# A change to a kernel

A Trainium2 kernel in raw Bass. Each change is traced through the code before it is run; then its result is given, and at the end why.

## The inputs

From the reference program:

~~~python
D_MODEL = 2048
BATCH = 1
SEQ = 256
DEPTH = 1
DEC_BATCH = 1
DEC_SEQ = 32
PAST_LEN = 128
CHUNK = 64
D_CONV = 1024
CONV_WIDTH = 31
N_HEADS = 16
N_KV_HEADS = 4
HEAD_DIM = 64
GROUP = N_HEADS // N_KV_HEADS
D_ATTN = N_HEADS * HEAD_DIM
KV_DIM = N_KV_HEADS * HEAD_DIM
D_MIX = D_CONV + D_ATTN
IN_COLS = 2 * D_CONV + D_ATTN + 2 * KV_DIM
ROT_DIM = HEAD_DIM // 4
ROPE_THETA = 500000.0
WINDOW = 128
WINDOW_CHUNKS = WINDOW // CHUNK
N_MEM = 256
MEM_HEADS = 4
MEM_HEAD_DIM = 128
D_MEM = MEM_HEADS * MEM_HEAD_DIM
PEER_HEADS = 8
N_KEYS = 128
N_EXPERTS = N_KEYS * N_KEYS
PEER_DK = 256
PEER_TOPK = 16
PEER_BLOCK = 256
EPS = 1e-6
NEG = -1e30
kernel_name = "hymba_conformer_swa_peer_stream_step"
~~~

The reference program's inputs, by name, type and shape:

~~~text
x_prompt: float32 [1, 256, 2048]
x_sample: float32 [1, 32, 2048]
mem_prompt: float32 [1, 256, 2048]
cache_conv: float32 [1, 1, 30, 1024]
cache_swa_k: float32 [1, 1, 128, 4, 64]
cache_swa_v: float32 [1, 1, 128, 4, 64]
cache_mem_k: float32 [1, 1, 256, 4, 128]
cache_mem_v: float32 [1, 1, 256, 4, 128]
norm_mix_g: float32 [1, 2048]
w_in: float32 [1, 2048, 3584]
conv_dw_w: float32 [1, 31, 1024]
conv_dw_b: float32 [1, 1024]
conv_ln_g: float32 [1, 1024]
conv_ln_b: float32 [1, 1024]
swa_sinks: float32 [1, 16]
w_out: float32 [1, 2048, 2048]
norm_cross_g: float32 [1, 2048]
norm_mem_g: float32 [1, 2048]
w_cq: float32 [1, 2048, 512]
w_ck: float32 [1, 2048, 512]
w_cv: float32 [1, 2048, 512]
w_co: float32 [1, 512, 2048]
norm_ffn_g: float32 [1, 2048]
peer_wq: float32 [1, 2048, 2048]
peer_subkeys: float32 [1, 8, 2, 128, 128]
peer_u: float32 [1, 16384, 2048]
peer_v: float32 [1, 16384, 2048]
norm_final_g: float32 [2048]
~~~

## The kernel

This version passes the check below. Parts that the changes do not touch are left out, as marked.

~~~python
from contextlib import ExitStack, contextmanager
import concourse.bass as bass
import numpy as np
from concourse import mybir
F32 = mybir.dt.float32
F32R = mybir.dt.float32r
U32 = mybir.dt.uint32
ALU = mybir.AluOpType
ACT = mybir.ActivationFunctionType
AX = mybir.AxisListType
ds = bass.ds
P = 128
D = 2048
DT = D // P
NP_, NS = 256, 32
N = NP_ + NS
MEM = 256
CONV = 1024
CT = CONV // P
TAPS = 31
HIST = TAPS - 1
XW = HIST + NP_ + HIST + NS
YW = XW - HIST
S0 = HIST + NP_
HD = 64
CHUNK = 64
# ... lines 27 to 35 left out
GLU0, VKQ0, MEM0, OUT0, CQ0, CO0, PQ0, U0, V0 = 0, 16, 28, 36, 52, 56, 60, 76, 204
SLOTS = V0 + 128
RAW = 4
AHEAD = 2
MEM_K0, MEM_STEP = 0, 4
MEM_PARTS = 8 * DT // MEM_STEP
MEM_TWICE = 12
CONV_VKQ = 3
LN_K0 = 6
SILU_K = {13: (0, 4), 15: (4, 8)}
# ... lines 46 to 51 stand in the diff
CO_NEXT = {8: 2, 11: 3}
NA = 32
NU = NP_ - NA
UNITS, HEADS = 18, 8
GROUP = P // NA
GROUPS = HEADS // GROUP
# ... lines 58 to 70 left out
EXP = {n + 1: p for n, p in TOP.items()}
GATES = {n + 2: p for n, p in TOP.items()}
# ... lines 73 to 80 left out
A_CHUNK = 4
# ... lines 82 to 92 left out
C_ID, C_ONE, C_IOTA, C_ROT, C_COS, C_SIN, C_TOK = 0, 128, 256, 384, 512, 800, 1088
# ... lines 94 to 102 left out
        self.eng, self.sem, self.n, self.it = eng, sem, 0, 0
    def done(self, ins, by=1):
        ins.then_inc(self.sem, by)
        self.n += by
    def wait(self, back=0):
        self.eng.wait_ge(self.sem, self.it + self.n - back)
# ... lines 109 to 115 left out
def swa_units():
    units = []
    for g in range(4):
        lo, t0 = HD * (g % 2), 4 * (g // 2)
        for c in range(4):
            k0, k1 = max(0, c - 2) * CHUNK, (c + 1) * CHUNK
# ... lines 122 to 127 left out
        units.append(dict(kind="sample", g=g, lo=lo, t0=t0, q0=NP_, nq=NS, subs=1, rows=P, nk=WINDOW + NS,
                          pieces=[(0, P, 5), (P, NS, 4)], sink=8 + g))
    return units
def build(nc, dr):
    swa = swa_units()
    ctx = ExitStack()
    with ctx:
        def sb(where, name, shape, dt=F32):
            return where.enter_context(nc.sbuf_tensor(name, shape, dt))
        def sem(name):
            return ctx.enter_context(nc.semaphore(name))
# ... lines 139 to 151 left out
        with ExitStack() as o:
            raw = sb(o, "raw", [P, RAW, DT, P])
        wl = sb(ctx, "wl", [P, RAW, DT, P], F32R)
        with ExitStack() as o:
            memsq, memT = sb(o, "memsq", [P, DT, MEM]), sb(o, "memT", [P, DT, MEM])
# ... lines 157 to 168 left out
        with e:
# ... lines 170 to 181 left out
            with ExitStack() as o:
                kvT = sb(o, "kvT", [P, 4, N])
# ... lines 184 to 188 left out
            with ExitStack() as o:
                sb(o, "over_B", [P, 2 * DT * N])
                with ExitStack() as o1:
                    xg = sb(o1, "xg", [P, DT, N])
# ... lines 193 to 254 left out
        with v:
            sb(v, "over_ring", [P, 3 * D])
            hin, hin_a = sb(v, "hin", [P, BLK, NU]), sb(v, "hin_a", [P, BLK, NA])
            gin = sb(v, "gin", [P, BLK, NP_])
            ah = sb(v, "ah", [P, 2, BLK, NP_], F32R)
            sb(v, "over_hbg", [P, 64])
            al = sb(v, "al", [P, 2, BLK, NP_], F32R)
        acc = ctx.enter_context(nc.psum_tensor("acc", [P, 4, 512], F32))
        mis = ctx.enter_context(nc.psum_tensor("mis", [P, 4, 512], F32))
        ident, ones, iota = cst[:, C_ID:C_ID + P], cst[:, C_ONE:C_ONE + P], cst[:, C_IOTA:C_IOTA + P]
# ... lines 265 to 267 left out
        banks = [[tile[:, c, :] for c in range(DC)] for tile in (acc, mis)]
        spare = hT[:].rearrange("p a n -> p (a n)")
        part3, sres = spare[0:NS, 0:D], spare[0:NS, D:2 * D]
        ssq, sroot, srstd, stmp = sqt[:, 0:16], sqt[:, 16:20], sqt[:, 20:24], sqt[:, 24:28]
        def bcast(ap, n, axis):
            return ap.unsqueeze(axis).broadcast_to(list(ap.shape[:axis]) + [n] + list(ap.shape[axis:]))
        const_in, par_in = sem("const_in"), sem("par_in")
# ... lines 275 to 281 stand in the diff
        split_hi, split_lo = sem("split_hi"), sem("split_lo")
        sq_done, sq_used = sem("sq_done"), sem("sq_used")
        stat_done, root_done, rstd_done = sem("stat_done"), sem("root_done"), sem("rstd_done")
        pool_own, dve_own = sem("pool_own"), sem("dve_own")
        gate_done, sig_done, sgr_done = sem("gate_done"), sem("sig_done"), sem("sgr_done")
        hist_in, cache_in, conv_dve = sem("hist_in"), sem("cache_in"), sem("conv_dve")
        hist_zero, eps_ready, early_out, top_ready = sem("hist_zero"), sem("eps_ready"), sem("early_out"), sem("top_ready")
        vt_done, vt_out = sem("vt_done"), sem("vt_out")
        rot_done, rope_done = sem("rot_done"), sem("rope_done")
# ... lines 291 to 323 left out
        def swa_scores(k, un):
            lo, t0, g = un["lo"], un["t0"], un["g"]
            rows = slice(lo, lo + HD)
            if un["kind"] == "prompt":
                k0, nk = un["keys"]
# ... lines 329 to 334 left out
        def swa_value(un, j, n):
            a, ln, tile = un["pieces"][n]
            return (mis[un["lo"]:un["lo"] + HD, 3, P * j:P * j + P], vtok[0:ln, tile, HD * un["g"]:HD * un["g"] + HD],
                    probT[0:ln, 2 * n + j, :])
        def swa_result(un):
            rows, t = slice(un["lo"], un["lo"] + HD), 8 + un["t0"]
            src = mis[rows, 3, 0:4 * un["nq"]].rearrange("p (t q) -> p t q", t=4)
            at = (rows, slice(t, t + 4), slice(un["q0"], un["q0"] + un["nq"]))
# ... lines 343 to 347 left out
        SWA = dict(units=swa, sems=sw, scores=swa_scores, value=swa_value, result=swa_result, scale=HD ** -0.5)
        block = ctx.enter_context(nc.Block())
        @block.sync
        def _(sp):
            sp.dma_start(par[:], dr["par"]).then_inc(par_in, 16)
            for n in range(4):
                sp.dma_start(hT[:, 4 * n:4 * n + 4, :], dr["xT"][:, 4 * n:4 * n + 4, :]).then_inc(x_in[n], 16)
                if n == 0:
                    sp.dma_start(raw[:, 0], dr["w_mix"][0]).then_inc(raw_in[0], 16)
            sp.dma_start(raw[:, 1], dr["w_mix"][1]).then_inc(raw_in[1], 16)
            sp.dma_start(cst[:], dr["cst"]).then_inc(const_in, 16)
            for s in range(2, RAW):
                sp.dma_start(raw[:, s], dr["w_mix"][s]).then_inc(raw_in[s], 16)
            def stream(name, base, start, n_iters):
                with sp.Fori(start, n_iters) as i:
                    for s in range(4):
                        sp.wait_ge(slot_used, slot_no(base, i, s) - RAW + 1)
                        sp.dma_start(raw[:, s], dr[name][4 * i + s]).then_inc(raw_in[s], 16)
            stream("w_mix", GLU0, 1, 5)
            sp.wait_ge(slot_used, VKQ0)
# ... lines 368 to 372 left out
            for b in range(NBLK):
                if b % 4 == 0:
                    sp.wait_ge(slot_used, MEM0 + b // 4 + 1)
                    s = b // 4
                    sp.dma_start(raw[:, s], dr["w_mem"][4 + s]).then_inc(raw_in[s], 16)
# ... lines 378 to 391 left out
            for n in range(120, 128):
                sp.wait_ge(slot_used, U0 + n - RAW + 1)
                sp.dma_start(raw[:, n % 4], dr["u"][n]).then_inc(raw_in[n % 4], 16)
# ... lines 395 to 408 left out
            def v_iteration(i, last):
                for s in range(16):
                    b = 2 * i + s // 8
                    sp.wait_ge(slot_used, slot_no(V0, i, s, 16) - RAW + 1)
                    sp.dma_start(raw[:, s % 4], dr["v"][16 * i + s]).then_inc(raw_in[s % 4], 16)
# ... lines 414 to 429 left out
            sp.wait_ge(slot_used, V0)
# ... lines 431 to 440 left out
        def _(act):
            def hi_next(base, i, s, stride=4):
                n = s + AHEAD
                act.wait_ge(raw_in[n % 4], 16 * (base // 4 + (stride // 4) * i + n // 4 + 1))
                act.activation(wh[:, n % 4], raw[:, n % 4], ACT.Copy).then_inc(hi_done, 1)
            def split(dst, src, gain):
                act.activation(dst, src, ACT.Copy, scale=gain).then_inc(split_hi, 1)
            def one(ap):
                return ap.rearrange("p a n -> p (a n)")
            def norm_root(n, src, which, count, cols=N):
                act.wait_ge(which, count)
                if n:
                    act.wait_ge(rstd_done, n)
                act.activation(root[:, 0:cols], src[:, 0:cols], ACT.Sqrt, bias=eps[:, 0:1], scale=1.0 / D).then_inc(root_done, 1)
            act.wait_ge(par_in, 16)
            for t in range(DT):
                if t % 4 == 0:
                    act.wait_ge(x_in[t // 4], 16)
                if t == 4:
                    act.wait_ge(raw_in[0], 16)
                    act.activation(wh[:, 0], raw[:, 0], ACT.Copy).then_inc(hi_done, 1)
                split(xh[:, t, :], hT[:, t, :], par[:, Q_GMIX + t:Q_GMIX + t + 1])
            act.wait_ge(raw_in[1], 16)
            act.activation(wh[:, 1], raw[:, 1], ACT.Copy).then_inc(hi_done, 1)
            def glu_iteration(i, first=False, last=False):
                for s in range(4):
                    if not (last and s >= 4 - AHEAD):
                        hi_next(GLU0, i, s)
                    if last:
                        for t in range(4 * s, 4 * s + 4):
                            act.activation(xg[:, t, :], hT[:, t, :], ACT.Copy, scale=par[:, Q_GMIX + t:Q_GMIX + t + 1]).then_inc(xg_ready, 1)
                    if first and s == 0:
                        act.wait_ge(eps_ready, 1)
                        norm_root(0, mis[:, 2], sq_used, 8)
# ... lines 475 to 481 left out
            act.wait_ge(lo_done, VKQ0)
            act.sem_inc(hi_done, OUT0 - VKQ0)
            for n in range(4):
                at = slice(4 * n, 4 * n + 4)
                act.wait_ge(mem_in[n], 16)
                act.activation(memsq[:, at, :], memT[:, at, :], ACT.Square).then_inc(mem_sq, 1)
                act.wait_ge(mem_sq, n + 1)
# ... lines 489 to 499 stand in the diff
                    if k in hooks:
                        hooks[k]()
                    if 0 <= k - 3 < n:
                        un = units[k - 3]
                        act.wait_ge(S["turned"], k - 2)
                        if k >= 4:
                            act.wait_ge(S["value"], k - 3)
                        R = un["rows"]
                        for m, (a, ln, _) in enumerate(un["pieces"]):
                            last = act.activation(probT[0:ln, 2 * m:2 * m + un["subs"], 0:R],
                                                  mis[0:ln, 2, 256 * m:256 * m + P * un["subs"]].rearrange("p (j r) -> p j r", r=P)[:, :, 0:R], ACT.Copy)
                        last.then_inc(S["turnout"], 1)
                    if 0 <= k - 4 < n:
                        act.wait_ge(S["value"], k - 3)
                        dh, _, src = A["result"](units[k - 4])
                        act.activation(dh, src, ACT.Copy).then_inc(S["valhi"], 1)
                    if k < n:
                        un, r = units[k], k % 2
                        R = un["rows"]
                        act.wait_ge(S["negmax"], k + 1)
                        if k >= 3:
                            act.wait_ge(S["turned"], k - 2)
                        for j in range(un["subs"]):
                            last = act.activation(prob[0:R, k % 3, 256 * j:256 * j + un["nk"]], mis[0:R, r, 256 * j:256 * j + un["nk"]], ACT.Exp,
                                                  bias=small[0:R, r, 2 + j:3 + j], scale=A["scale"], accum_out=small[0:R, r, 6 + j:7 + j])
                        if A is SWA:
                            last = act.activation(small[:, r, 8:8 + un["subs"]], small[:, r, 4:4 + un["subs"]], ACT.Exp)
                        last.then_inc(S["prob"], 1)
            def ln_squares():
# ... lines 529 to 533 left out
            def ln_rootf():
                act.wait_ge(ln_var, 1)
                act.activation(root[:], acc[:, 1, 0:N], ACT.Sqrt, bias=eps[:, 0:1], scale=1.0 / CONV).then_inc(ln_root, 1)
            def conv_silu(t0, t1):
                act.wait_ge(ln_scaled, 1)
                for t in range(t0, t1):
                    act.activation(y[:, t, :], y[:, t, :], ACT.Silu, bias=par[:, Q_LB + t:Q_LB + t + 1],
                                   scale=par[:, Q_LG + t:Q_LG + t + 1]).then_inc(silu_done, 1)
            def conv_hi(t0, t1):
# ... lines 543 to 553 stand in the diff
                act.activation(mvtok[:, :, 2 * P * h:2 * P * h + 2 * P], mis[:, h, :].rearrange("p (m c) -> p m c", m=2),
                               ACT.Copy).then_inc(vt_out, 1)
            act.wait_ge(split_lo, DT + CT)
            act.wait_ge(slot_used, OUT0)
            act.wait_ge(early_out, 16 * 7)
            with act.Fori(0, 4) as i:
                for s in range(4):
                    hi_next(OUT0, i, s)
                    act.wait_ge(acc_free, slot_no(OUT0, i, s) + 5)
                    split(one(bh[:, ds(4 * i + s, 1), :]), one(hT[:, ds(4 * i + s, 1), :]), par[:, ds(Q_GCROSS + 4 * i + s, 1)])
            def cross_exp(h):
# ... lines 565 to 568 left out
                for t, (rows, src) in enumerate(((P, mis[:, 0, 0:MEM]), (P, mis[:, 0, MEM:2 * MEM]), (NS, sample_bank(h)[0:NS, 0:MEM]))):
                    last = act.activation(cprob[0:rows, r, MEM * t:MEM * t + MEM], src, ACT.Exp, bias=small[0:rows, r, 3 + t:4 + t],
                                          scale=P ** -0.5, accum_out=small[0:rows, r, 6 + t:7 + t])
                last.then_inc(cr["prob"], 1)
            def cross_turnout(h):
# ... lines 574 to 576 left out
                act.activation(probT[:].rearrange("p a b -> p (a b)"), mis[:, 2, :], ACT.Copy)
                act.activation(probS[:].rearrange("p a b -> p (a b)"), sample_bank(h)[:, MEM:MEM + 2 * NS], ACT.Copy).then_inc(cr["turnout"], 1)
            def cross_hi(h):
                act.wait_ge(cr["value"], h + 1)
                act.activation(ch[:, h, :], mis[:, 3, 0:N], ACT.Copy).then_inc(cr["valhi"], 1)
# ... lines 582 to 626 left out
            def normal_hi():
                for j in range(DT):
                    if j % 4 == 0:
# ... lines 630 to 632 left out
                        else:
                            act.wait_ge(slot_used, U0)
                    split(xuh[:, j, :], xn[:, j, 0:NU], par[:, Q_GFFN + j:Q_GFFN + j + 1])
            def pq_scores(i, s):
# ... lines 637 to 640 left out
                act.activation(stok[rows, SAMPLE_UNIT + h // 4, s % 2, :], mis[rows, s % 2, 2 * P:3 * P], ACT.Copy).then_inc(pq_out, 1)
# ... lines 642 to 651 left out
            def gelu_of(it_before):
                act.wait_ge(acc_free, slot_no(U0, it_before, 3) + 5)
# ... lines 654 to 667 left out
            def half_evac(q):
                act.wait_ge(slot_used, U0 + 2 * q + 2)
                if q >= 2:
                    act.wait_ge(acc_free, U0 + 2 * q + 2)
                c = 2 * (q % 2)
                act.activation(hsum[:, q % 2], acc[:, c:c + 2, NU:2 * NU], ACT.Copy).then_inc(half_out, 1)
            act.sem_inc(gelu_done, 1)
            def row_evac(to, c, count):
                if c == 0:
                    act.wait_ge(xrow_turned, count)
                act.activation(to[:, 512 * c:512 * c + 512], mis[:, c, :], ACT.Copy).then_inc(xrow_out, 1)
            def hst_evac(s):
                if s == 0:
                    act.wait_ge(hst_turned, 1)
                act.activation(hst[0:NS, 512 * s:512 * s + 512], mis[0:NS, s, :], ACT.Copy).then_inc(hst_copied, 1)
            def four_times(count):
                act.wait_ge(xs_ready, count)
                act.activation(xs4[:], bcast(xs[:], P // NS, 2), ACT.Copy).then_inc(xs4_ready, 1)
            def gelu_a(c):
                at = slice(A_CHUNK * c, A_CHUNK * c + A_CHUNK)
                act.wait_ge(dot_a_done, A_CHUNK * c + A_CHUNK)
                act.activation(hs_a[:, 1, at], hs_a[:, 0, at], ACT.Gelu).then_inc(gelu_a_done, 1)
# ... lines 690 to 715 left out
            def act_hi(b, r):
                act.wait_ge(prod_done, b + 1)
                act.activation(ah[:, r], gin[:], ACT.Copy).then_inc(ah_done, 1)
# ... lines 719 to 746 left out
            act.wait_ge(slot_used, V0)
# ... lines 748 to 755 left out
        def _(dve):
            own = Own(dve, dve_own)
            def lo_next(base, i, s, stride=4):
                n = s + AHEAD
                dve.wait_ge(hi_done, slot_no(base, i, s, stride) + AHEAD + 1)
                dve.tensor_tensor(wl[:, n % 4], raw[:, n % 4], wh[:, n % 4].bitcast(F32), ALU.subtract).then_inc(lo_done, 1)
            def slot_ready(base, i, s, stride=4):
                dve.wait_ge(slot_used, slot_no(base, i, s, stride) + 1)
# ... lines 764 to 768 left out
            def norm_recip(n, src, cols=N):
                r, t = rstd[:, RSTD[n], 0:cols], root[:, 0:cols]
                dve.wait_ge(root_done, n + 1)
                own.done(dve.reciprocal(r, t))
                own.wait(0)
                own.done(dve.tensor_scalar(t, src[:, 0:cols], 1.0 / D, EPS, ALU.mult, ALU.add))
                for _ in range(2):
                    own.wait(0)
                    own.done(dve.tensor_tensor(t, t, r, ALU.mult))
                own.wait(0)
                own.done(dve.tensor_scalar(t, t, -0.5, 1.5, ALU.mult, ALU.add))
                own.wait(0)
                dve.tensor_tensor(r, r, t, ALU.mult).then_inc(rstd_done, 1)
                dve.wait_ge(rstd_done, n + 1)
            dve.sem_inc(acc_free, 4)
# ... lines 784 to 786 left out
            for t in range(DT):
                if t == 4:
                    dve.wait_ge(hi_done, 1)
                    dve.tensor_tensor(wl[:, 0], raw[:, 0], wh[:, 0].bitcast(F32), ALU.subtract).then_inc(lo_done, 1)
                split(xl[:, t, :], hT[:, t, :], par[:, Q_GMIX + t:Q_GMIX + t + 1], xh[:, t, :], t + 1)
            dve.wait_ge(hi_done, 2)
            dve.tensor_tensor(wl[:, 1], raw[:, 1], wh[:, 1].bitcast(F32), ALU.subtract).then_inc(lo_done, 1)
            def conv(ct, first, n0, n1):
                for n in range(n0, n1):
                    a = n % 2
                    if n == 31:
                        own.wait(0)
                        dve.tensor_tensor(one(y[:, ds(ct, 1), 0:NP_]), cacc[:, 0, 0:NP_], cacc[:, 1, 0:NP_], ALU.add)
                        dve.tensor_tensor(one(y[:, ds(ct, 1), NP_:N]), cacc[:, 0, S0:YW], cacc[:, 1, S0:YW], ALU.add).then_inc(conv_dve, 1)
# ... lines 801 to 813 left out
            def glu_iteration(i, with_conv, first=False, last=False):
                for s in range(4):
# ... lines 816 to 820 left out
                    if s % 2 == 0:
                        if not (first and s == 0):
                            dve.wait_ge(sig_done, 2 * i + s // 2)
                        dve.tensor_tensor(gsb[:, 0, :], acc[:, s, 0:N], rstd[:, 1, :], ALU.mult).then_inc(gate_done, 1)
                        dve.wait_ge(gate_done, 2 * i + s // 2 + 1)
                        dve.sem_inc(acc_free, 1)
                    else:
                        dve.wait_ge(sgr_done, 2 * i + s // 2 + 1)
                        ct = 2 * i + s // 2
                        dve.tensor_tensor(one(glu[:, ds(ct, 1), HIST:HIST + NP_]), acc[:, s, 0:NP_], gsb[:, 2, 0:NP_], ALU.mult)
                        dve.tensor_tensor(one(glu[:, ds(ct, 1), HIST + S0:XW]), acc[:, s, NP_:N], gsb[:, 2, NP_:N], ALU.mult).then_inc(acc_free, 1)
# ... lines 832 to 835 left out
            dve.wait_ge(acc_free, GLU0 + 8)
# ... lines 837 to 839 left out
            for i in (2, 3):
                dve.wait_ge(acc_free, GLU0 + 4 + 4 * i)
                glu_iteration(i, True, last=i == 3)
            dve.sem_inc(lo_done, OUT0 - VKQ0)
            dve.wait_ge(acc_free, VKQ0 + 4)
            def vkq(n):
                s = n % 4
                slot_ready(VKQ0, 0, n)
                if n < 4:
                    dve.tensor_tensor(kvT[:, s, :], acc[:, s, 0:N], rstd[:, 1, :], ALU.mult).then_inc(acc_free, 1)
                else:
# ... lines 851 to 865 stand in the diff
                ops = [bank[:, 0:N], sin, cos, sqt[:]]
                parts = [[kvT[:, 2 + j, :]] + ops] if j < 2 else list(q_parts(j - 2, *ops))
                dve.wait_ge(rot_done, n + 1)
                if n:
                    dve.wait_ge(rope_done, n)
                for x, other, sn, cs, tmp in parts:
                    own.done(dve.tensor_tensor(tmp, other, sn, ALU.mult))
                    own.done(dve.tensor_tensor(x, x, cs, ALU.mult))
                own.wait(0)
# ... lines 875 to 882 stand in the diff
                    if k in hooks:
                        hooks[k]()
                    if 0 <= k - 4 < n:
                        dve.wait_ge(S["valhi"], k - 3)
                        dh, dl, src = A["result"](units[k - 4])
                        dve.tensor_tensor(dl, src, dh.bitcast(F32), ALU.subtract).then_inc(S["vallo"], 1)
                    if k < n:
                        un, r = units[k], k % 2
                        R, m = un["rows"], un["subs"]
                        dve.wait_ge(S["score"], k + 1)
                        if k >= 2:
                            dve.wait_ge(S["prob"], k - 1)
                            dve.wait_ge(S["norm"], k - 1)
                        src = mis[0:R, r, :].rearrange("p (j c) -> p j c", j=2)[:, 0:m, 0:un["nk"]]
                        own.done(dve.tensor_reduce(small[0:R, r, 0:m], src, AX.X, ALU.max))
                        own.wait(0)
                        if A is SWA:
                            c = un["sink"]
                            own.done(dve.scalar_tensor_tensor(small[:, r, 2:2 + m], small[:, r, 0:m], -A["scale"], negsink[:, c:c + m], ALU.mult, ALU.min))
                            own.wait(0)
                            dve.tensor_tensor(small[:, r, 4:4 + m], small[:, r, 2:2 + m], sinks[:, c:c + m], ALU.add).then_inc(S["negmax"], 1)
                        else:
                            dve.tensor_scalar(small[0:R, r, 2:2 + m], small[0:R, r, 0:m], -A["scale"], None, ALU.mult).then_inc(S["negmax"], 1)
                    if 0 <= k - 1 < n:
                        un, r = units[k - 1], (k - 1) % 2
                        R, m = un["rows"], un["subs"]
                        dve.wait_ge(S["prob"], k)
                        tot = small[0:R, r, 6:6 + m]
                        if A is SWA:
                            own.done(dve.tensor_tensor(tot, tot, small[0:R, r, 8:8 + m], ALU.add))
                            own.wait(0)
                        own.done(dve.reciprocal(small[0:R, r, 10:10 + m], tot))
                        own.wait(0)
                        for j in range(m):
                            p = prob[0:R, (k - 1) % 3, 256 * j:256 * j + un["nk"]]
                            last = dve.tensor_scalar(p, p, small[0:R, r, 10 + j:11 + j], None, ALU.mult)
                        last.then_inc(S["norm"], 1)
            def ln_center():
                dve.wait_ge(ln_stat, 1)
                dve.tensor_scalar(sqt[:], acc[:, 0, 0:N], 1.0 / CONV, None, ALU.mult).then_inc(ln_mean, 1)
                dve.wait_ge(ln_mean, 1)
                dve.tensor_tensor(y[:], y[:], bcast(sqt[:], CT, 1), ALU.subtract).then_inc(ln_mean, 1)
            def ln_scale():
# ... lines 926 to 929 left out
                dve.tensor_tensor(y[:], y[:], bcast(sqsum[:], CT, 1), ALU.mult).then_inc(ln_scaled, 1)
            def conv_lo(t0, t1):
                for t in range(t0, t1):
                    dve.wait_ge(split_hi, DT + t + 1)
                    dve.tensor_tensor(xl[:, t, :], y[:, t, :], xh[:, t, :].bitcast(F32), ALU.subtract).then_inc(split_lo, 1)
            dve.wait_ge(rope_done, ROPE_EARLY)
# ... lines 936 to 943 stand in the diff
                if k - 1 in CONV_HI_K:
                    conv_lo(*CONV_HI_K[k - 1])
            def mem_evac(m):
                slot_ready(MEM0, 0, m)
                dve.tensor_tensor(mkvT[:, m, :], acc[:, 2 + m % 2, 0:MEM], rstd[:, 0, 0:MEM], ALU.mult).then_inc(acc_free, 1)
            def out_lo(n):
                lo_next(OUT0, 0, n - AHEAD)
            steps = {k: lambda k=k: early(k) for k in range(MEM_K0 + 21)}
            attention(SWA, {**steps, LN_K0 + 1: lambda: (ln_center(), early(LN_K0 + 1)), LN_K0 + 6: lambda: (ln_scale(), early(LN_K0 + 6)),
                            21: lambda: out_lo(0), 23: lambda: out_lo(1)})
            with dve.Fori(0, 4) as i:
                for s in range(4):
# ... lines 956 to 958 left out
                    dve.tensor_tensor(t, t, acc[:, s, 0:N], ALU.add).then_inc(acc_free, 1)
                    dve.wait_ge(acc_free, slot_no(OUT0, i, s) + 5)
                    split(one(bl[:, ds(4 * i + s, 1), :]), t, par[:, ds(Q_GCROSS + 4 * i + s, 1)],
                          one(bh[:, ds(4 * i + s, 1), :]), DT + CT + 4 * i + s + 1)
            def cross_query(h):
                slot_ready(CQ0, 0, h)
                dve.tensor_tensor(qcT[:, h, :], acc[:, h, 0:N], rstd[:, 0, :], ALU.mult).then_inc(acc_free, 1)
# ... lines 966 to 986 left out
            def co_sum(m):
# ... lines 988 to 991 left out
                dve.tensor_tensor(hT[:, m, :], hT[:, m, :], co_bank(m), ALU.add).then_inc(co_free, 1)
# ... lines 993 to 1019 left out
            for m in range(DT):
                co_sum(m)
                if 8 <= m < 12:
                    dve.wait_ge(co_free, m + 1)
                    dve.sem_inc(acc_free, 1)
# ... lines 1025 to 1029 left out
            def pq(i, first):
                for s in range(4):
# ... lines 1032 to 1042 left out
                    dve.tensor_tensor(qp[:, s % 2, :], acc[:, s, 0:N], rstd[:, 1, :], ALU.mult).then_inc(acc_free, 1)
# ... lines 1044 to 1089 left out
            def u_evac(q):
# ... lines 1091 to 1095 left out
                dve.tensor_tensor(hbg[:, c:c + 2, :], acc[:, c:c + 2, 0:NU], hsum[:, q % 2], ALU.add).then_inc(acc_free, 2)
# ... lines 1097 to 1108 left out
            def sample_picks():
                dve.scalar_tensor_tensor(eidx[:].rearrange("p (a r) -> p a r", a=2), gij[:, 1, SAMPLE_UNIT:UNITS, :], float(NKEYS),
                                         gij[:, 2, SAMPLE_UNIT:UNITS, :], ALU.mult, ALU.add).then_inc(eidx_ready, 1)
                own.wait(0)
                own.done(dve.tensor_copy(gsp[:].rearrange("p (a r) -> p a r", a=2), gij[:, 0, SAMPLE_UNIT:UNITS, :]))
            def head_cells(pair):
# ... lines 1115 to 1124 left out
                dve.scalar_tensor_tensor(cell[:, t, h:h + 2], blk[:], float((P - 1) * BLK * NP_), cellf[:], ALU.mult, ALU.add).then_inc(cells_ready, 1)
                if t == 1:
                    own.done(dve.tensor_copy(own_rows[:, 0, h:h + 2], expert[:, t, h:h + 2]))
                    own.wait(0)
                    dve.tensor_scalar(own_rows[:, 1, h:h + 2], expert[:, t, h:h + 2], float(NA), cst[:, C_TOK + 2:C_TOK + 3],
                                      ALU.mult, ALU.add).then_inc(own_ready, 1)
# ... lines 1131 to 1227 left out
            def product(b):
                dve.wait_ge(hg_in, 80 * (b + 1))
                dve.tensor_tensor(gin[:, :, 0:NU], hin[:], gin[:, :, 0:NU], ALU.mult)
                dve.tensor_tensor(gin[:, :, NU:NP_], hin_a[:], gin[:, :, NU:NP_], ALU.mult).then_inc(prod_done, 1)
# ... lines 1232 to 1236 left out
            def pick_add(g):
# ... lines 1238 to 1245 left out
                dve.scalar_tensor_tensor(xrow[:], ring[:, g % 2, :], asp[:, g:g + 1], xrow[:], ALU.mult, ALU.add).then_inc(vsum_done, 1)
            def sample_sum(n):
# ... lines 1248 to 1254 left out
                if n < 4:
                    other = (sres, ring[0:NS, 0, :], ring[0:NS, 1, :], part3)[n]
                    dve.tensor_tensor(xrow[0:NS, :], xrow[0:NS, :], other, ALU.add).then_inc(part_sum, 1)
# ... lines 1258 to 1303 left out
            for n, t in enumerate((1, 0)):
                dve.wait_ge(fin_sq, DC * n + DC)
                dve.tensor_reduce(ssq[:, 12 + t:13 + t], ssq[:, DC * t:DC * t + DC], AX.X, ALU.add).then_inc(fin_sum, 1)
                dve.wait_ge(fin_sum, n + 1)
                final_rstd(t, P)
                for c in range(DC):
                    at = slice(512 * c, 512 * c + 512)
                    dve.scalar_tensor_tensor(yout[:, t, at], banks[t][c], srstd[:, t:t + 1], gfb[:, at], ALU.mult, ALU.mult).then_inc(y_ready, 1)
        @block.tensor
        def _(pe):
# ... lines 1314 to 1325 left out
            def slot(base, i, s, mh, ml, cols=N, before=None, stride=4, freed=None):
                g = slot_no(base, i, s, stride)
                pe.wait_ge(lo_done, g + 1)
                pe.wait_ge(acc_free, g + 1)
                product(acc[:, s % 4, 0:cols], (s % 4, lambda j: j), lambda j: mh[:, j, 0:cols], lambda j: ml[:, j, 0:cols],
                        DT, before, freed).then_inc(slot_used, 1)
            def u_slot(i, s, first=False):
                g = slot_no(U0, i, s)
                pe.wait_ge(lo_done, g + 1)
                pe.wait_ge(acc_free, g + 1)
                for j in range(DT):
                    if first:
                        pe.wait_ge(split_lo, 3 * DT + CT + j + 1)
                    pe.matmul(acc[:, s, 0:2 * NU], wh[:, s, j, :], xu[:, j, 0:2 * NU], start=(j == 0), stop=False)
                    ins = pe.matmul(acc[:, s, 0:NU], wl[:, s, j, :], xuh[:, j, :], start=False, stop=(j == DT - 1))
                ins.then_inc(slot_used, 1)
            def squares(n0, bank, cols):
                for c in range(8):
                    n = n0 + c
                    pe.wait_ge(sq_done, n + 1)
                    for j in range(2):
                        ins = pe.matmul(mis[:, bank, 0:cols], ones, sqb[:, n % 2, j, 0:cols], start=(c == 0 and j == 0), stop=(c == 7 and j == 1))
                    ins.then_inc(sq_used, 1)
            slot(GLU0, 0, 0, xh, xl, before=lambda j: pe.wait_ge(split_lo, j + 1))
            pe.wait_ge(const_in, 16)
            squares(0, 2, N)
            for s in range(1, 4):
                slot(GLU0, 0, s, xh, xl)
# ... lines 1354 to 1380 stand in the diff
                if j < 2:
                    ins = pe.matmul(bank[:, 0:N], rotm, kvT[:, 2 + j, :], start=True, stop=True)
                else:
# ... lines 1384 to 1405 stand in the diff
                    for f in fill.get(k, ()):
                        f()
                    if 0 <= k - 2 < n:
                        un, r = units[k - 2], (k - 2) % 3
                        R = un["rows"]
                        pe.wait_ge(S["norm"], k - 1)
                        if k >= 3:
                            pe.wait_ge(S["turnout"], k - 2)
                        for m, (a, ln, _) in enumerate(un["pieces"]):
                            for j in range(un["subs"]):
                                ins = pe.transpose(mis[0:ln, 2, 256 * m + P * j:256 * m + P * j + R],
                                                   prob[0:R, r, 256 * j + a:256 * j + a + ln], ident[0:R, 0:R])
                        ins.then_inc(S["turned"], 1)
                    if 0 <= k - 3 < n:
                        un = units[k - 3]
                        pe.wait_ge(S["turnout"], k - 2)
                        if k >= 4:
                            pe.wait_ge(S["vallo"], k - 3)
                        np_ = len(un["pieces"])
                        for j in range(un["subs"]):
                            for m in range(np_):
                                out, vals, pt = A["value"](un, j, m)
# ... lines 1428 to 1434 stand in the diff
                pe.wait_ge(ln_added, 2)
# ... lines 1436 to 1444 stand in the diff
                    pe.wait_ge(acc_free, MEM0 + m + 3)
                for j in range(MEM_STEP * part, MEM_STEP * part + MEM_STEP):
                    if m == 0 and j % 4 == 0:
                        pe.wait_ge(mem_ready, j // 4 + 1)
                    ins = pe.matmul(acc[:, 2 + m % 2, 0:MEM], raw[:, m % 4, j, :], memT[:, j, :], start=(j == 0), stop=(j == DT - 1))
                if part == 3:
                    ins.then_inc(slot_used, 1)
            fill = {k: [lambda k=k: turn(ROPE_EARLY + k)] for k in range(10 - ROPE_EARLY)}
            for n in range(MEM_PARTS):
                fill.setdefault(MEM_K0 + mem_step(n), []).append(lambda n=n: mem_part(n // 4, n % 4))
            attention(SWA, {LN_K0 - 1: lambda: pe.wait_ge(rope_done, 10), LN_K0: ln_sum, LN_K0 + 4: ln_varf}, fill)
            pe.wait_ge(acc_free, OUT0 + 4)
            for h in range(2):
                for m in range(2):
                    for j in range(2):
                        ins = pe.transpose(mis[:, h, 256 * m + P * j:256 * m + P * j + P], mkvT[:, 4 + 2 * h + j, P * m:P * m + P], ident)
                ins.then_inc(vt_done, 1)
            pe.wait_ge(split_lo, DT + CT)
# ... lines 1463 to 1466 left out
            def total(bank):
                pe.matmul(mis[:, bank, 0:N], ones, sqsum[:], start=True, stop=True).then_inc(stat_done, 1)
            def cross_scores(h):
                pe.wait_ge(acc_free, CQ0 + h + 5)
                if h == 0:
                    pe.wait_ge(vt_out, 6)
# ... lines 1473 to 1477 left out
                pe.matmul(sample_bank(h)[0:NS, 0:MEM], qcT[:, h, NP_:N], smkT[:, h, :], start=True, stop=True).then_inc(cr["score"], 1)
# ... lines 1479 to 1501 left out
            def co_part(m, heads):
# ... lines 1503 to 1508 left out
                if heads[-1] == MH - 1:
                    ins.then_inc(co_done if m % 4 < 3 else slot_used, 1)
            def in_query0(j):
                pe.wait_ge(split_lo, DT + CT + j + 1)
# ... lines 1513 to 1560 left out
            def normed(j):
                pe.wait_ge(split_lo, 2 * DT + CT + j + 1)
# ... lines 1563 to 1575 left out
            def scores(i, s, first):
                pe.wait_ge(acc_free, slot_no(PQ0, i, s) + 5)
# ... lines 1578 to 1584 left out
                pe.matmul(mis[rows, s % 2, 2 * P:3 * P], qp[:, s % 2, NP_:N], keys, start=True, stop=True).then_inc(pq_score, 1)
# ... lines 1586 to 1617 left out
            def residual():
                pe.wait_ge(hst_copied, 4)
                for t in (1, 0):
                    for d in range(DT):
                        if t == 0 and d % 4 == 0:
                            pe.wait_ge(acc_free, V0 + 1 + d // 4)
# ... lines 1624 to 1627 left out
            def v_iteration(i, last=False):
                for s in range(16):
# ... lines 1630 to 1650 left out
                    ins.then_inc(slot_used, 1)
# ... lines 1652 to 1656 left out
        def _(pool):
# ... lines 1658 to 1670 left out
            with pool.Fori(0, 4) as i:
                for s in range(2):
                    n = 2 * i + s
                    pool.wait_ge(sig_done, n + 1)
                    pool.wait_ge(acc_free, GLU0 + 4 + 2 * n)
                    if s == 0:
                        pool.wait_ge(rstd_done, 1)
                    pool.tensor_tensor(gsb[:, 2, :], gsb[:, 1, :], rstd[:, 1, :], ALU.mult).then_inc(sgr_done, 1)
            pool.wait_ge(acc_free, VKQ0 + 4)
            pool.wait_ge(hist_zero, 1)
# ... lines 1681 to 1686 stand in the diff
                    own.wait(0)
                own.done(pool.tensor_tensor(sqsum[:], y[:, 0, :] if t == 1 else sqsum[:], y[:, t, :], ALU.add))
            pool.wait_ge(slot_used, MEM0)
            pool.dma_start(ckT[:], dr["ckT"]).then_inc(cache_in, 16)
            pool.dma_start(vtok[:, 5, :], dr["cv"]).then_inc(cache_in, 16)
            pool.memset(zero[:], 0.0).then_inc(zeroed, 1)
            pool.wait_ge(conv_dve, CT)
            own.wait(0)
            pool.tensor_tensor(sqsum[:], sqsum[:], y[:, CT - 1, :], ALU.add).then_inc(ln_added, 1)
            pool.wait_ge(rope_done, ROPE.index(1) + 1)
            pool.dma_start(dr["nkv_p"], kvT[:, 0:4, P:NP_]).then_inc(early_out, 16)
            pool.dma_start(dr["nkv_s"], kvT[:, 0:4, NP_:N]).then_inc(early_out, 16)
            pool.wait_ge(cache_in, 32)
            pool.dma_start(dr["nk_old"], ckT[:, :, NS:WINDOW]).then_inc(early_out, 16)
            pool.dma_start(dr["nv_old"], vtok[NS:WINDOW, 5, :]).then_inc(early_out, 16)
            for c in range(1, 4):
                pool.wait_ge(ln_sq, c + 1)
                if c == 1:
                    own.done(pool.tensor_tensor(sqacc[:], sqb[:, 0], sqb[:, 1], ALU.add))
# ... lines 1706 to 1715 left out
            pool.wait_ge(acc_free, OUT0 + 4)
# ... lines 1717 to 1719 left out
            with pool.Fori(0, 4) as i, own.loop(i, 0, 4, 8):
                for s in range(4):
                    t = one(hT[:, ds(4 * i + s, 1), :])
                    pool.wait_ge(acc_free, slot_no(OUT0, i, s) + 5)
# ... lines 1724 to 1731 left out
            pool.wait_ge(slot_used, CO0)
            pool.dma_start(skT[:], dr["skT"]).then_inc(sk_in, 16)
            for m in range(DT):
# ... lines 1735 to 1739 left out
                pool.tensor_tensor(sqsum[:], sqsum[:], (sqt, root)[m % 2][:], ALU.add).then_inc(co_sq_used, 1)
            pool.wait_ge(co_sq_used, DT)
            pool.sem_inc(sq_done, 1)
            pool.wait_ge(slot_used, PQ0)
            pool.wait_ge(rstd_done, 4)
            for a in range(4):
                pool.tensor_tensor(xn[:, 4 * a:4 * a + 4, :], hT[:, 4 * a:4 * a + 4, 0:NP_], bcast(rstd[:, 1, 0:NP_], 4, 1), ALU.mult).then_inc(xn_ready, 1)
# ... lines 1747 to 1820 left out
def tiles(x):
# ... lines 1822 to 1911 left out
~~~

## The check

Each version is built for the chip and then run in the instruction-level simulator with its race detector on. The run must end, and the outputs must be finite and agree with the reference within bounds. A version can fail by a data race, a semaphore race, a deadlock, NaN or inf, wrong values, a read of memory that it has not written, or a refusal by the build. The simulator fills memory that was never written with NaN and refuses most reads of bytes that still belong to an earlier tile. The race detector takes semaphore waits and drains, with what follows from them, as order. Queue order serves between TensorE's matmuls and transposes, except in the row-tile case below; on another engine it does not order a compute instruction's write after an earlier compute instruction's read, whatever the distance. It also counts as data races, when nothing orders them, two engines on one PSUM bank and 32-partition quadrant, reads included; two matmuls from different row tiles of one tiling mode into one bank and quadrant; and two Pool instructions in which different Q7 cores both read or both write the same 16 partitions, the cores being counted from each operand's start partition. A wait on an engine's compute instruction covers its earlier compute instructions. Most reads of SBUF or PSUM bytes last written under another tensor's name are refused, padding included.

## Change 1, to the kernel above

~~~diff
--- before.py
+++ after.py
@@ -46,6 +46,10 @@
 CONV_HI_K = {14: (0, 2), 16: (2, 4), 17: (4, 6), 18: (6, 8)}
 ROPE = (0, 2, 3, 4, 5, 1, 6, 7, 8, 9)
 ROPE_EARLY = 5
+VKQ_TURN = {4: 0, 6: 1, 7: 2, 8: 3, 9: 4}
+VKQ_ROPE = {5: 0, 7: 1, 8: 2, 9: 3, 10: 4}
+VKQ_CONV = (16, 16, 16, 16, 16, 12, 16, 12, 12, 12, 12, 4)
+MEM_STAT, MEM_RECIP = 8, 10
 RSTD = (1, 0, 0, 1, 0)
 XROW_IT, HST_IT, TURN_S = 29, 30, 1
 XROW_EVAC, HST_EVAC = 4 * XROW_IT + TURN_S + 1, 4 * HST_IT + TURN_S + 1
@@ -275,7 +279,7 @@
         mem_in = [sem(f"mem_in{n}") for n in range(4)]
         x_in = [sem(f"x_in{n}") for n in range(4)]
         xg_ready = sem("xg_ready")
-        mem_sq, mem_ready, mem_stat = sem("mem_sq"), sem("mem_ready"), sem("mem_stat")
+        mem_sq, mem_ready, mem_stat, mem_added = sem("mem_sq"), sem("mem_ready"), sem("mem_stat"), sem("mem_added")
         raw_in = [sem(f"raw_in{n}") for n in range(RAW)]
         hi_done, lo_done, slot_used = sem("hi_done"), sem("lo_done"), sem("slot_used")
         acc_free = sem("acc_free")
@@ -489,11 +493,12 @@
                 for m in range(4 * n, 4 * n + 4):
                     ins = act.activation(memT[:, m, :], memT[:, m, :], ACT.Copy, scale=par[:, Q_GMEM + m:Q_GMEM + m + 1])
                 ins.then_inc(mem_ready, 1)
-            for n, (bank, ln, tiles) in enumerate(((0, P, (0, 2)), (1, P, (2, 3)), (2, CHUNK, (3, 4)), (3, NS, (4, 5)))):
-                act.wait_ge(vt_done, 1 + n)
+            norm_root(1, mis[:, 3], mem_stat, 1, MEM)
+            for n, (bank, at, ln, tiles) in enumerate(((2, 0, P, (0, 2)), (3, 0, P, (2, 3)), (3, 256, CHUNK, (3, 4)), (1, 0, NS, (4, 5)))):
+                act.wait_ge(vt_done, 3 if n == 1 else 1 + n)
                 nt = tiles[1] - tiles[0]
                 act.activation(vtok[0:ln, tiles[0]:tiles[1], :],
-                               mis[0:ln, bank, 0:256 * nt].rearrange("p (t c) -> p t c", t=nt), ACT.Copy).then_inc(vt_out, 1)
+                               mis[0:ln, bank, at:at + 256 * nt].rearrange("p (t c) -> p t c", t=nt), ACT.Copy).then_inc(vt_out, 1)
             def attention(A, hooks):
                 S, units, n = A["sems"], A["units"], len(A["units"])
                 for k in range(n + 4):
@@ -543,11 +548,9 @@
                 for t in range(t0, t1):
                     act.wait_ge(silu_done, t + 1)
                     act.activation(xh[:, t, :], y[:, t, :], ACT.Copy).then_inc(split_hi, 1)
-            def mem_root():
-                norm_root(1, acc[:, 1], mem_stat, 1, MEM)
             def out_hi(n):
                 hi_next(OUT0, 0, n - AHEAD)
-            attention(SWA, {MEM_K0: mem_root, LN_K0 + 2: ln_squares, LN_K0 + 5: ln_rootf, **{k: lambda t=t: conv_silu(*t) for k, t in SILU_K.items()},
+            attention(SWA, {LN_K0 + 2: ln_squares, LN_K0 + 5: ln_rootf, **{k: lambda t=t: conv_silu(*t) for k, t in SILU_K.items()},
                             **{k: lambda t=t: conv_hi(*t) for k, t in CONV_HI_K.items()}, 20: lambda: out_hi(0), 21: lambda: out_hi(1)})
             for h in range(2):
                 act.wait_ge(vt_done, 5 + h)
@@ -851,15 +854,16 @@
                     for dst, src, r in q_parts(n - 4, acc[:, s, 0:N], rstd[:, 1, :]):
                         ins = dve.tensor_tensor(dst, src, r, ALU.mult)
                     ins.then_inc(acc_free, 1)
-                steps = 32 * (CT - CONV_VKQ)
-                for m in range(steps * n // 12, steps * (n + 1) // 12):
+                for m in range(sum(VKQ_CONV[:n]), sum(VKQ_CONV[:n + 1])):
                     conv(CONV_VKQ + m // 32, False, m % 32, m % 32 + 1)
+                if n in VKQ_ROPE:
+                    rope(VKQ_ROPE[n])
+                if n == MEM_RECIP:
+                    norm_recip(1, mis[:, 3], MEM)
             def q_parts(t, *others):
                 yield [qch[:, :, ds(t, 1), :].rearrange("p c a q -> p (c a) q")] + [
                     o[:, 0:NP_].rearrange("p (c q) -> p c q", q=CHUNK) for o in others]
                 yield [one(qsm[:, ds(t, 1), :])] + [o[:, NP_:N] for o in others]
-            for n in range(12):
-                vkq(n)
             def rope(n):
                 j = ROPE[n]
                 bank = mis[:, n % 2, :] if n < ROPE_EARLY else acc[:, 0, :]
@@ -875,8 +879,8 @@
                 for x, other, sn, cs, tmp in parts:
                     ins = dve.tensor_tensor(x, x, tmp, ALU.add)
                 ins.then_inc(rope_done, 1)
-            for n in range(ROPE_EARLY):
-                rope(n)
+            for n in range(12):
+                vkq(n)
             def attention(A, hooks):
                 S, units, n = A["sems"], A["units"], len(A["units"])
                 for k in range(n + 4):
@@ -936,8 +940,6 @@
             def early(k):
                 if k < 10 - ROPE_EARLY:
                     rope(ROPE_EARLY + k)
-                if k == MEM_K0 + 1:
-                    norm_recip(1, acc[:, 1], MEM)
                 for m in range(8):
                     if k == MEM_K0 + mem_step(4 * m + 3) + 1:
                         mem_evac(m)
@@ -1354,27 +1356,12 @@
             with pe.Fori(1, 4) as i:
                 for s in range(4):
                     slot(GLU0, i, s, xh, xl)
-            for n in range(12):
-                pe.wait_ge(raw_in[n % 4], 16 * (VKQ0 // 4 + n // 4 + 1))
-                pe.wait_ge(acc_free, VKQ0 + n + 1)
-                for j in range(DT):
-                    if n == 0 and j % 4 == 0:
-                        pe.wait_ge(xg_ready, j + 4)
-                    ins = pe.matmul(acc[:, n % 4, 0:N], raw[:, n % 4, j, :], xg[:, j, :], start=(j == 0), stop=(j == DT - 1))
-                ins.then_inc(slot_used, 1)
-            pe.wait_ge(rstd_done, 1)
-            pe.wait_ge(acc_free, VKQ0 + 4 + 12)
-            for n, (bank, starts, ln) in enumerate(((0, (0, P), P), (1, (CHUNK,), P), (2, (P + CHUNK,), CHUNK), (3, (NP_,), NS))):
-                for a, k0 in enumerate(starts):
-                    for j in range(2):
-                        ins = pe.transpose(mis[0:ln, bank, 256 * a + P * j:256 * a + P * j + P], kvT[:, j, k0:k0 + ln], ident)
-                ins.then_inc(vt_done, 1)
             def turn(n):
                 j = ROPE[n]
-                if n < 2:
-                    pe.wait_ge(vt_out, 1 + n)
-                elif n < ROPE_EARLY:
-                    pe.wait_ge(rope_done, n - 1)
+                if n < ROPE_EARLY:
+                    pe.wait_ge(acc_free, VKQ0 + 4 + 2 + j + 1)
+                    if n >= 2:
+                        pe.wait_ge(rope_done, n - 1)
                 else:
                     pe.wait_ge(rope_done, n)
                 bank = mis[:, n % 2, :] if n < ROPE_EARLY else acc[:, 0, :]
@@ -1384,22 +1371,42 @@
                     pe.matmul(bank[:, 0:NP_], rotm, qch[:, :, j - 2, :], start=True, stop=True)
                     ins = pe.matmul(bank[:, NP_:N], rotm, qsm[:, j - 2, :], start=True, stop=True)
                 ins.then_inc(rot_done, 1)
-            for n in range(2):
-                turn(n)
-            pe.wait_ge(mem_sq, 4)
-            for m in range(DT):
-                ins = pe.matmul(acc[:, 1, 0:MEM], ones, memsq[:, m, :], start=(m == 0), stop=(m == DT - 1))
-            ins.then_inc(mem_stat, 1)
-            for n in range(2, ROPE_EARLY):
-                turn(n)
+            for n in range(12):
+                pe.wait_ge(raw_in[n % 4], 16 * (VKQ0 // 4 + n // 4 + 1))
+                pe.wait_ge(acc_free, VKQ0 + n + 1)
+                for j in range(DT):
+                    if n == 0 and j % 4 == 0:
+                        pe.wait_ge(xg_ready, j + 4)
+                    ins = pe.matmul(acc[:, n % 4, 0:N], raw[:, n % 4, j, :], xg[:, j, :], start=(j == 0), stop=(j == DT - 1))
+                ins.then_inc(slot_used, 1)
+                if n in VKQ_TURN:
+                    turn(VKQ_TURN[n])
+                if n == MEM_STAT:
+                    pe.wait_ge(mem_added, 1)
+                    for m in range(4):
+                        ins = pe.matmul(mis[:, 3, 0:MEM], ones, memsq[:, m, :], start=(m == 0), stop=(m == 3))
+                    ins.then_inc(mem_stat, 1)
+            pe.wait_ge(rstd_done, 2)
+            pe.wait_ge(rope_done, ROPE_EARLY)
+            for bank, at, starts, ln in ((2, 0, (0, P), P), (3, 0, (CHUNK,), P), (3, 256, (P + CHUNK,), CHUNK), (1, 0, (NP_,), NS)):
+                for a, k0 in enumerate(starts):
+                    for j in range(2):
+                        c = at + 256 * a + P * j
+                        ins = pe.transpose(mis[0:ln, bank, c:c + P], kvT[:, j, k0:k0 + ln], ident)
+                ins.then_inc(vt_done, 1)
+            pe.wait_ge(acc_free, VKQ0 + 4 + 12)
             def attention(A, hooks, fill):
                 S, units, n = A["sems"], A["units"], len(A["units"])
                 for k in range(n + 3):
                     if k in hooks:
                         hooks[k]()
                     if k < n:
+                        if k == 1:
+                            pe.wait_ge(vt_out, 4)
                         if k >= 2:
                             pe.wait_ge(S["prob"], k - 1)
+                        if units[k]["kind"] == "sample":
+                            pe.wait_ge(cache_in, 32)
                         for out, q, keys in A["scores"](k, units[k]):
                             ins = pe.matmul(out, q, keys, start=True, stop=True)
                         ins.then_inc(S["score"], 1)
@@ -1428,7 +1435,6 @@
                                 ins = pe.matmul(out, vals, pt, start=(m == 0), stop=(m == np_ - 1))
                         ins.then_inc(S["value"], 1)
             def ln_sum():
-                pe.wait_ge(rstd_done, 2)
                 pe.wait_ge(ln_added, 1)
                 pe.matmul(acc[:, 0, 0:N], ones, sqsum[:], start=True, stop=True).then_inc(ln_stat, 1)
             def ln_varf():
@@ -1436,9 +1442,6 @@
                 for j in range(2):
                     ins = pe.matmul(acc[:, 1, 0:N], ones, sqacc[:, j, :], start=(j == 0), stop=(j == 1))
                 ins.then_inc(ln_var, 1)
-            pe.wait_ge(rope_done, ROPE_EARLY)
-            pe.wait_ge(vt_out, 4)
-            pe.wait_ge(cache_in, 32)
             def mem_part(m, part):
                 if part == 0:
                     pe.wait_ge(raw_in[m % 4], 16 * (MEM0 // 4 + m // 4 + 1))
@@ -1681,6 +1684,15 @@
             pool.wait_ge(hist_in, 16)
             pool.dma_start(dr["nconv_p"], glu[:, :, NP_:NP_ + HIST]).then_inc(early_out, 16)
             pool.dma_start(dr["nconv_s"], glu[:, :, XW - HIST:XW]).then_inc(early_out, 16)
+            for n in range(1, 4):
+                pool.wait_ge(mem_sq, n + 1)
+                if n > 1:
+                    own.wait(0)
+                ins = pool.tensor_tensor(memsq[:, 0:4, :], memsq[:, 0:4, :], memsq[:, 4 * n:4 * n + 4, :], ALU.add)
+                if n < 3:
+                    own.done(ins)
+                else:
+                    ins.then_inc(mem_added, 1)
             for t in range(1, CT - 1):
                 pool.wait_ge(conv_dve, t + 1)
                 if t > 1:
~~~

### Trace

1. Hunks in order.
- Constants: `VKQ_TURN`, `VKQ_ROPE`, `VKQ_CONV`, `MEM_STAT`, `MEM_RECIP`.
- New semaphore `mem_added`.
- ACT: `norm_root(1, mis[:, 3], mem_stat, 1, MEM)` precedes the v evacuations, which now read banks 2, 3, 3 (offset 256) and 1.
- ACT: hook `mem_root` removed.
- DVE: conv steps follow the table; `rope(0..4)` and `norm_recip(1, mis[:, 3], MEM)` move inside `vkq`; the separate rope loop and the `early` reciprocal go.
- PE: early turns and the memory statistic move into the 12-slot loop; v transposes move after it with new banks.
- PE: the `vt_out` and `cache_in` waits move inside `attention`; `ln_sum` loses its `rstd_done` wait.
- Pool: three adds fold `memsq` into its first four tiles, ending in `mem_added`.

2. Conv counts. The old total is 32 * (8 - 3) = 160. The new prefix sums are 16, 32, 48, 64, 80, 92, 108, 120, 132, 144, 156, 160. All 160 steps run once, in the same order. Inserted `own.done` calls raise `own.n`; a later `own.wait(back)` then covers at least the older conv operations it covered before, since the extra increments lie between them. Closed.

3. Does each early turn wait for the right tile? `acc_free` is 4 ahead: VKQ slot m evacuated gives 16+4+m+1. Tile j=0 is `kvT[:, 2]`, slot 2. Tile j>=2 is q tile j-2, slot 4+(j-2) = j+2. The wait `VKQ0 + 4 + 2 + j + 1` is that evacuation exactly: turn(0) waits 23, turn(1) (j=2) waits 25, turn(4) (j=5) waits 28. Thus PE's read follows the DVE write, and DVE's same-engine read in `rope` follows through `rot_done`. Closed.

4. Can PE and DVE wait in a circle?
- After slot 4, turn(0) waits for slot 2's evacuation; DVE has slot 2 available.
- DVE rope(0), after vkq(5), needs turn(0); PE goes on to slot 5 after it.
- After slot 6, turn(1) needs evacuation 4. rope(1), after vkq(7), needs turn(1), which precedes slot 7.
- After slot 7, turn(2) needs `rope_done` 1, made after vkq(5).
- After slot 8, turn(3) needs `rope_done` 2, made after vkq(7).
- After slot 9, turn(4) needs `rope_done` 3, made after vkq(8). rope(4) comes after vkq(10).
- Slot 9 needs `acc_free` 26, evacuation 5, which precedes rope(0). Slot 11 needs evacuation 7, before rope(1).
Every edge points backward. No cycle.

5. Banks of the early turns. turn(0) and turn(1) write mis 0 and 1. turn(2) into bank 0 waits `rope_done` 1, after DVE read bank 0; turn(3) into bank 1 waits 2; turn(4) into bank 0 waits 3. Printed GLU-time statistics use only mis 2. `sqt` is reused between ropes under `dve.wait_ge(rope_done, n)`. Its placement is left out, so an overlay live during VKQ cannot be checked. No other printed VKQ-time instruction touches `sqt`.

6. The Pool adds. For n=1 the wait is `mem_sq` 2, covering ACT's squares of tiles 0..7. For n=2 and 3 the waits are 3 and 4, with `own.wait(0)` making the previous in-place sum complete. The last has `mem_added`. Both operands are F32 in SBUF, legal for GpSimd, and start at partition 0, so each core keeps its own 16 partitions. ACT reads `memT`, not `memsq`, afterwards. The final sums cover {0,4,8,12} and so on; PE adds four of them with start at m=0 and stop at m=3: all 16 tiles, once. Values hold.

7. Does the statistic at slot 8 stall? PE waits `mem_added`. Pool first needs `acc_free` 20 and the history inputs; ACT needs `mem_in`. The issue lines for `mem_in` are left out. Even if they followed the reloads for all twelve VKQ slots, the last reload would need only `slot_used` 27-4+1 = 24, while slot 8 has already given 25. ACT's `norm_root` needs `mem_stat`, given after slot 8, and `rstd_done` 1. DVE needs `root_done` 2 only after vkq(10). None of these producers waits for a later PE slot. Closed.

8. Bank 3 sequence: PE writes 256 columns, `mem_stat`, ACT reads, `root_done` 2, DVE reads, `rstd_done` 2. The PE waits `rstd_done` 2 before transposing into it, so no two engines meet there. `norm_recip` writes `rstd[:, 0]` (RSTD[1]=0), while VKQ evacuations use `rstd[:, 1]`. Root was released by `rstd_done` 1. Good.

9. v transposes. `rope_done` 5 frees banks 0 and 1 and covers the old `kvT` writes. `rstd_done` 2 frees bank 3, and also bank 2 since norm 0 precedes it. Two `vt_done` groups share bank 3; would ACT read it while PE writes the second? ACT uses `act.wait_ge(vt_done, 3 if n == 1 else 1 + n)`, so both are complete. The second group's start flag clears only bits; the Trainium skill's PSUM page says data stay, so columns 0..255 survive. Reads `at:at + 256*nt` give 0:512, 0:256, 256:512, 0:256, matching the writes and the partition counts 128, 128, 64, 32.

10. Attention entry. Score k=0 writes mis 0, whose last reader was rope(4), covered by `rope_done` 5. It needs K tile j=0 and q tiles j=2..5 for g=0, exactly the five early ropes. Meanwhile ACT may still empty 1, 2 and 3. At k=1 the wait `vt_out` 4 precedes the write of mis 1; the first transpose into mis 2 is at k=2 and the first value into mis 3 at k=3, later in PE order. `vtok` tiles 0..4 are therefore written. Closed.

11. The later `cache_in` wait: tile 5 of `vtok` is named by the printed sample pieces, and sample scores wait 32 before issue; the value is three steps later. Pool issues those loads after `conv_dve` 7 and `slot_used` 28, both produced before DVE or PE needs attention progress. Did the old early wait order something else? `sqsum` is still guarded by `ln_added`. Nothing printed leaned on it.

12. Removed waits. `ln_sum` at k=6 writes acc 0, guarded by the hook's `rope_done` 10 at k=5; `rstd_done` 2 is already waited. turn(5) onward writes acc 0 after PE's `acc_free` 32. acc 1 no longer carries the memory statistic, so `ln_varf` loses one predecessor only. `mem_evac` reads `rstd[:, 0]` after DVE's own `rstd_done` 2 wait inside `norm_recip`.

13. Weighing: no printed fault. The riskiest new access is the shared use of bank 3, by the statistic and then by two transpose groups; it is closed by `pe.wait_ge(rstd_done, 2)` and by ACT's wait for `vt_done` 3. The remaining doubt is the unseen placement of `sqt`. The forecast is that the version passes.

Verdict before the run: it passes the check (chance of passing: 87 in 100).

### Result

The version passed the check. It also gave the right result on a Trainium2 chip.

## Why change 1 passed

A near version failed with a data race:

~~~text
PsumBankConflict: PSUM bank conflict (core 0): Activation READ(mis) and the earlier PE WRITE(mis) both use PSUM bank 7, partitions 0-31, and nothing orders them: the earlier instruction is PE instruction #997 and engine Activation is only synchronized with PE instructions through #995.
Prior Instruction I-7313 :  PE Matmult out=[dt.float32@mis_set+1920:[[2048, 64], [1, 128]]] in=[dt.float32@cst_set:[[1091, 128], [1, 128]], dt.float32@kvT_set+480:[[1152, 128], [1, 64]]] start_tensor_calc=True stop_tensor_calc=True is_transpose=True tile_size=(128, 64) tile_position=(0, 0)  update:S[vt_done]++1
[cut]
~~~

From that version to this one:

~~~diff
--- before.py
+++ after.py
@@ -496,5 +496,5 @@
             norm_root(1, mis[:, 3], mem_stat, 1, MEM)
             for n, (bank, at, ln, tiles) in enumerate(((2, 0, P, (0, 2)), (3, 0, P, (2, 3)), (3, 256, CHUNK, (3, 4)), (1, 0, NS, (4, 5)))):
-                act.wait_ge(vt_done, 1 + n)
+                act.wait_ge(vt_done, 3 if n == 1 else 1 + n)
                 nt = tiles[1] - tiles[0]
                 act.activation(vtok[0:ln, tiles[0]:tiles[1], :],
~~~

The easiest place to break is PSUM tensor `mis`, index 3, which now takes two V transpose groups: columns 0 to 255 for `(3, 0, (CHUNK,), P)` and 256 to 511 for `(3, 256, (P + CHUNK,), CHUNK)`. PE issues the second group right after the first, with no wait between them. ACT's evacuation n = 1 reads only the first group's columns, but a bank conflict goes by bank and 32-partition quadrant, not by column; the PSUM page and the checker's message agree.

In the near version ACT waited `1 + n`, so 2 for n = 1. That orders it after the first bank 3 group only. The message shows this: PE #997, a transpose that increments `vt_done` and reads 64 columns from `kvT_set+480`, writes bank 7 (`mis` index 3), while Activation is synchronized only through #995. Offset 480 is 288 + 192, tile 1 from P + CHUNK: the second group's last transpose.

Here `act.wait_ge(vt_done, 3 if n == 1 else 1 + n)` makes ACT wait for both groups. The fourth group goes to index 1, so nothing more enters bank 3 until attention. In the kernel before the change each V group had its own bank, so `1 + n` was enough. Before the transposes, `pe.wait_ge(rstd_done, 2)` puts them after the ACT and DVE reads of the statistic in that bank.

The trace in hindsight. The forecast was right. Step 9 decided it: it found both `vt_done` groups in bank 3 and closed the doubt with the wait for 3, the line the near run singles out. Step 8 closed the earlier use of that bank by the statistic. Recounted: 160 conv steps, `acc_free` 23, 25 and 28 for turns 0, 1 and 4, and the 16 squared tiles. Step 5 left the placement of `sqt` open, and step 7 the lines that issue `mem_in`; the simulator's pass, with its race detector, settles both for the checker, and the chip run gave a right result.

To carry over. When transpose groups that had separate PSUM banks are packed into one and PE issues them with no wait between them, check that the engine emptying the first group waits for the last of their writes to that bank and quadrant, even where the columns are disjoint.
